# A change to a kernel

A Trainium2 kernel in Tile for eight cores. Each change is traced through the code before it is run; then its result is given, and at the end why.

## The inputs

From the reference program:

~~~python
D_MODEL = 1024
BATCH = 1
SEQ = 2048
DEPTH = 1
N_ATTN_HEADS = 4
ATTN_HEAD_DIM = 64
ATTN_V_DIM = 2 * ATTN_HEAD_DIM
ATTN_WIDTH = N_ATTN_HEADS * ATTN_V_DIM
LRU_WIDTH = D_MODEL - ATTN_WIDTH
LRU_BLOCKS = 8
LRU_BLOCK_DIM = LRU_WIDTH // LRU_BLOCKS
LRU_CONV_WIDTH = 4
LRU_CONV_LEFT = 2
LRU_C = 8.0
N_DIRECTIONS = 2
IN_WIDTH = 3 * ATTN_WIDTH + 2 * LRU_WIDTH
D_FF = 2816
FFN_CONV_WIDTH = 3
FFN_CONV_LEFT = (FFN_CONV_WIDTH - 1) // 2
Q_BLOCK = 128
NORM_EPS = 1e-6
kernel_name = "hymba_diffattn_rglru_convglu_encoder"
_drawn_inputs = setup_float32
def setup_float32(seed: int = 0) -> dict:
    key = jax.random.key(0)
    ks = jax.random.split(key, 24)
    f32 = jnp.float32
    def nrm(k, shape, scale):
        return jax.random.normal(k, shape, f32) * scale
    a0 = jax.random.uniform(ks[12], (DEPTH, N_DIRECTIONS, LRU_WIDTH), f32, 0.9, 0.999)
    s0 = a0 ** (1.0 / LRU_C)
    lru_lambda = jnp.log(s0) - jnp.log1p(-s0)
    return {
        "x": jax.random.normal(ks[0], (BATCH, SEQ, D_MODEL), f32),
        "attn_norm_g": 1.0 + nrm(ks[1], (DEPTH, D_MODEL), 0.02),
        "w_in": nrm(ks[2], (DEPTH, D_MODEL, IN_WIDTH), D_MODEL ** -0.5),
        "lambda_q1": nrm(ks[3], (DEPTH, ATTN_HEAD_DIM), 0.1),
        "lambda_k1": nrm(ks[4], (DEPTH, ATTN_HEAD_DIM), 0.1),
        "lambda_q2": nrm(ks[5], (DEPTH, ATTN_HEAD_DIM), 0.1),
        "lambda_k2": nrm(ks[6], (DEPTH, ATTN_HEAD_DIM), 0.1),
        "subln_g": 1.0 + nrm(ks[7], (DEPTH, ATTN_V_DIM), 0.02),
        "lru_conv_w": nrm(ks[8], (DEPTH, LRU_CONV_WIDTH, LRU_WIDTH), LRU_CONV_WIDTH ** -0.5),
        "lru_conv_b": nrm(ks[9], (DEPTH, LRU_WIDTH), 0.02),
        "lru_w_a": nrm(ks[10], (DEPTH, N_DIRECTIONS, LRU_BLOCKS, LRU_BLOCK_DIM, LRU_BLOCK_DIM), LRU_BLOCK_DIM ** -0.5),
        "lru_b_a": nrm(ks[11], (DEPTH, N_DIRECTIONS, LRU_WIDTH), 0.1),
        "lru_w_x": nrm(ks[13], (DEPTH, N_DIRECTIONS, LRU_BLOCKS, LRU_BLOCK_DIM, LRU_BLOCK_DIM), LRU_BLOCK_DIM ** -0.5),
        "lru_b_x": nrm(ks[14], (DEPTH, N_DIRECTIONS, LRU_WIDTH), 0.1),
        "lru_lambda": lru_lambda,
        "w_out": nrm(ks[15], (DEPTH, D_MODEL, D_MODEL), D_MODEL ** -0.5),
        "ffn_norm_g": 1.0 + nrm(ks[16], (DEPTH, D_MODEL), 0.02),
        "w_up": nrm(ks[17], (DEPTH, D_MODEL, 2 * D_FF), D_MODEL ** -0.5),
        "ffn_conv_w": nrm(ks[18], (DEPTH, FFN_CONV_WIDTH, 2 * D_FF), FFN_CONV_WIDTH ** -0.5),
        "ffn_conv_b": nrm(ks[19], (DEPTH, 2 * D_FF), 0.02),
        "w_down": nrm(ks[20], (DEPTH, D_FF, D_MODEL), D_FF ** -0.5),
        "final_norm_g": 1.0 + nrm(ks[21], (D_MODEL,), 0.02),
    }
def setup_float32(seed=0):
    import zlib
    import numpy as np
    out = dict(_drawn_inputs(seed))
    spreads = {}
    factors = {'lambda_q1': 3.932,
     'lambda_k1': 2.854,
     'lambda_q2': 8.0,
     'subln_g': 5.196,
     'lru_b_a': 5.804,
     'lru_b_x': 4.545,
     'ffn_norm_g': 4.282,
     'ffn_conv_b': 4.373,
     'final_norm_g': 2.746}
    for name, (base, spread) in spreads.items():
        noise = np.random.default_rng([zlib.crc32(name.encode()), seed]).standard_normal(out[name].shape)
        drawn = base * np.exp(spread * noise) if base else spread * noise
        out[name] = __import__('jax').numpy.asarray(drawn.astype(out[name].dtype))
    for name, factor in factors.items():
        out[name] = (out[name] * factor).astype(out[name].dtype)
    return out
def setup_inputs():
    return {k: jnp.asarray(v).astype(jnp.bfloat16) for k, v in setup_float32(0).items()}
~~~

## The kernel

This version passes the check below. Lines that stand in the diff are not repeated here, as marked.

~~~python
import numpy as np
import ml_dtypes
import concourse.bass as bass
import concourse.tile as tile
from concourse import mybir
BF = mybir.dt.bfloat16
F32 = mybir.dt.float32
AF = mybir.ActivationFunctionType
ALU = mybir.AluOpType
AX = mybir.AxisListType
GROUPS = [list(range(8))]
EPS = 1e-6
# ... lines 13 to 19 stand in the diff
    return {
        "lru_conv_w": (None, None, ch),
        "lru_conv_b": (None, ch),
        "lru_w_a": (None, None, ch, None, None),
        "lru_b_a": (None, None, ch),
        "lru_w_x": (None, None, ch, None, None),
        "lru_b_x": (None, None, ch),
        "lru_lambda": (None, None, ch),
    }
def _tables():
# ... lines 30 to 46 stand in the diff
def kernel(tc, ins, outs):
    nc = tc.nc
    with tc.tile_pool(name="sb", bufs=1) as sb, tc.tile_pool(
        name="ps", bufs=1, space=bass.MemoryType.PSUM
# ... lines 51 to 57 stand in the diff
        n = f"{name}_{cnt[0]}"
        return sb.tile(shape, dt, offset=off, name=n, tag=n)
    def P(shape, bank, name, dt=F32):
        cnt[0] += 1
        n = f"{name}_{cnt[0]}"
        return ps.tile(shape, dt, offset=bank * 2048, name=n, tag=n)
    cur = [0]
    def C(shape, dt, name):
        size = int(np.prod(shape[1:])) * (2 if dt == BF else 4)
        size = (size + 31) // 32 * 32
        t = T(shape, dt, cur[0], name)
        cur[0] += size
        return t
    pid = nc.partition_id()
    aug_np, corr_np, sc_np = _tables()
    aug_d = nc.inline_tensor(aug_np, name="aug_tab")
    sc_d = nc.inline_tensor(sc_np, name="sc_tab")
    ct_np = np.concatenate(
# ... lines 76 to 91 stand in the diff
    gatt32 = C([128, 8], F32, "gatt32")
    gffn = C([128, 8], BF, "gffn")
    gffn32 = C([128, 8], F32, "gffn32")
# ... lines 95 to 104 stand in the diff
    wga = C([64, 2, 64], BF, "wga")
    wgx = C([64, 2, 64], BF, "wgx")
    dg = C([64, 4, 128], BF, "dg")
    lq = C([128, 4, 64], BF, "lq")
# ... lines 109 to 228 stand in the diff
            pe.matmul(px[:], dg[:, t, :], xr[:, c * 512 + t : c * 512 + t + 512], start=t == 0, stop=t == 3)
        dve.tensor_scalar(xcb[:, cs], px[:], lpar32[:, 4:5], None, ALU.add)
        for w, i, dst in ((wga, 5, th_r), (wgx, 6, th_i)):
# ... lines 232 to 343 stand in the diff
        dve.scalar_tensor_tensor(tau[:, cs], uu[:, cs], 0.25, tau[:, cs], ALU.add, ALU.mult)
# ... lines 345 to 351 stand in the diff
    dve.tensor_tensor_scan(hh[0:64, :], aa[0:64, :], uu[0:64, :], 0.0, ALU.mult, ALU.add)
    dve.tensor_tensor_scan(
# ... lines 354 to 391 stand in the diff
                        pe.matmul(
                            s[:, jj, 0 : nr * 128], kt, qv[1][:, 0:nr, :], start=True, stop=True,
                            skip_group_check=True,
                        )
                    if nr < 4:
                        pe.matmul(
                            s[:, jj, nr * 128 : 512], kt, qv[0][:, nr:4, :], start=True, stop=not dia,
                            skip_group_check=True,
                        )
                    if dia:
                        pe.matmul(
                            s[:, jj, nr * 128 : nr * 128 + 128], ident, corr, start=False, stop=True,
                            skip_group_check=True,
                        )
                pt = T([128, 2, 512], BF, O_PT + 2 * KB * (npt[0] % 3), "pt")
                npt[0] += 1
                act.activation(pt[:], s[:], AF.Exp, scale=0.125)
                pts.append(pt)
            def pv(jp):
                for jj in range(2):
                    j = 2 * jp + jj
                    for b in range(4):
                        pe.matmul(
                            po[b // 2][:, b % 2, :], pts[jp][:, jj, b * 128 : (b + 1) * 128], V[:, j, :],
                            start=j == 0 and b % 2 == 0, stop=j == 15, skip_group_check=True,
                        )
            scores(0)
            for jp in range(1, 8):
# ... lines 420 to 561 stand in the diff
            cc.wait_inc(recv, 16, acquire=[ev[:]])
        nc.sync.dma_start(
            out=outs[0][0].rearrange("(r t p) n -> t p r n", r=8, t=2)[t], in_=ev[:]
        )
~~~

## The check

Each version is built for the chip and then run in the instruction-level simulator with its race detector on. The run must end, and the outputs must be finite and agree with the reference within bounds. A version can fail by a data race, a semaphore race, a deadlock, NaN or inf, wrong values, a read of memory that it has not written, or a refusal by the build. The simulator fills memory that was never written with NaN and refuses most reads of bytes that still belong to an earlier tile. Tile gives a tile its slot at its first write; tiles of one tag take their slots in the order in which the code first writes them, while other ready work may be reordered; a deadlock over slots is found when the kernel is built. The race detector takes semaphore waits and drains, with what follows from them, as order. Queue order serves between TensorE's matmuls and transposes, except in the row-tile case below; on another engine it does not order a compute instruction's write after an earlier compute instruction's read, whatever the distance. It also counts as data races, when nothing orders them, two engines on one PSUM bank and 32-partition quadrant, reads included; two matmuls from different row tiles of one tiling mode into one bank and quadrant; and two Pool instructions in which different Q7 cores both read or both write the same 16 partitions, the cores being counted from each operand's start partition. A wait on an engine's compute instruction covers its earlier compute instructions. Most reads of SBUF or PSUM bytes last written under another tensor's name are refused, padding included.

## Change 1, to the kernel above

~~~diff
--- before.py
+++ after.py
@@ -13,7 +13,6 @@
 D = 1024
 S = 2048
 DFF = 2816
-NT = 258
 KB = 1024
 def input_shard_spec():
     ch = ("core_a", "core_b", "hbm")
@@ -30,17 +29,18 @@
     bf = ml_dtypes.bfloat16
     t = np.arange(S)
     hi, lo = (t // 128) * 128.0, (t % 128) * 1.0
-    one = np.ones(S)
-    aug = np.zeros((8, 3, 4, S), np.float32)
+    one, zero = np.ones(S), np.zeros(S)
+    aug = np.zeros((8, 3, 5, S), np.float32)
     corr = np.zeros((8, 128, 128), np.float32)
     sc = np.zeros((8, 4), np.float32)
     j = np.arange(128)[:, None]
     i = np.arange(128)[None, :]
     for r in range(8):
         c = 8.0 * 2.0 ** (-2 * (r // 2 + 1))
-        aug[r, 0] = np.stack([-c * hi, -c * lo, one, one])
+        aug[r, 0] = np.stack([-c * hi, -c * lo, one, one, zero])
         aug[r, 1] = -aug[r, 0]
-        aug[r, 2] = np.stack([one, one, c * hi, c * lo])
+        aug[r, 1, 2:4] = -1.0
+        aug[r, 2] = np.stack([one, one, c * hi, c * lo, one])
         corr[r] = -2.0 * c * np.maximum(j - i, 0)
         sc[r] = [1.0 - r % 2, -(r % 2), 0.0 if r == 0 else 1.0, 0.0 if r == 7 else 1.0]
     return aug.astype(bf), corr.astype(bf), sc
@@ -51,7 +51,7 @@
     ) as ps:
         _body(tc, nc, ins, outs, sb, ps)
 def _body(tc, nc, ins, outs, sb, ps):
-    pe, act, dve, pool = nc.tensor, nc.scalar, nc.vector, nc.gpsimd
+    pe, act, dve, pool, sp = nc.tensor, nc.scalar, nc.vector, nc.gpsimd, nc.sync
     cnt = [0]
     def T(shape, dt, off, name):
         cnt[0] += 1
@@ -76,16 +76,10 @@
         [np.broadcast_to(np.eye(128, dtype=np.float32), (8, 128, 128)), corr_np.astype(np.float32)], 2
     ).astype(ml_dtypes.bfloat16)
     ct_d = nc.inline_tensor(np.ascontiguousarray(ct_np), name="ct_tab")
-    O_WOUT = 10 * KB
-    O_WUP = 26 * KB
-    O_A = O_WUP + 44 * KB
-    O_WDN = O_WUP + 88 * KB
-    O_R = O_WDN + 44 * KB
-    x = ins["x"]
+    halo_d = nc.dram_tensor("halo_rows", [8, 2, D], BF)
     ctab = C([128, 256], BF, "ctab")
     ident, corr = ctab[:, 0:128], ctab[:, 128:256]
     ident2t = C([128, 64], BF, "ident2t")
-    ones = C([128, 128], BF, "ones")
     eps = C([128, 2], F32, "eps")
     sct = C([128, 4], F32, "sct")
     gatt = C([128, 8], BF, "gatt")
@@ -95,10 +89,8 @@
     gsub = C([128, 1], BF, "gsub")
     gsub32 = C([128, 1], F32, "gsub32")
     gfin = C([128, D], BF, "gfin")
-    cwf = C([128, 3, 44], BF, "cwf")
-    cwf32 = C([128, 3, 44], F32, "cwf32")
-    cbf = C([128, 44], BF, "cbf")
-    cbf32 = C([128, 44], F32, "cbf32")
+    cwr = C([44, 4, 128], BF, "cwr")
+    cw32 = C([128, 4, 44], F32, "cw32")
     lpar = C([128, 8], BF, "lpar")
     lpar32 = C([128, 8], F32, "lpar32")
     kk = C([128, 6], F32, "kk")
@@ -109,120 +101,192 @@
     lp = C([128, 2, 64], F32, "lp")
     ls = C([128, 4], F32, "ls")
     fac = C([128, 1], F32, "fac")
-    ssq = C([128, 16], F32, "ssq")
-    rst = C([128, 16], F32, "rst")
-    mhalf = C([128, 16], F32, "mhalf")
+    ssq = C([128, 4], F32, "ssq")
+    mhalf = C([128, 4], F32, "mhalf")
     rs = C([128, 16], F32, "rs")
-    fss = C([128, 4], F32, "fss")
+    rso = C([128, 8], F32, "rso")
+    fss = C([128, 8], F32, "fss")
+    hcol = C([128, 8, 2], BF, "hcol")
+    O_WOUT = 9 * KB
     assert cur[0] <= O_WOUT, cur[0]
-    xst = [T([128, 2, D], BF, O_A + 4 * KB * i, "xst") for i in range(8)]
-    win = T([128, 8, 384], BF, O_A + 32 * KB, "win")
-    def load_x(i):
-        nc.sync.dma_start(
-            out=xst[i][:],
-            in_=x[0, i * 256 : (i + 1) * 256, :].rearrange("(t p) n -> p t n", p=128),
-        )
+    O_WUP = O_WOUT + 16 * KB
+    O_WDN = O_WUP + 88 * KB
+    O_R = O_WDN + 44 * KB
+    cur[0] = O_R
+    rQ = C([69, 8, 512], BF, "rQ")
+    QR = C([69, 8, 256], BF, "QR")
+    V = C([128, 16, 129], BF, "V")
+    O_PT = cur[0]
+    cur[0] += 6 * KB
+    oS = [C([128, 8, 128], BF, "oS") for _ in range(2)]
+    cS = [C([128, 8, 128], BF, "cS") for _ in range(2)]
+    yr = C([128, 4, 256], BF, "yr")
+    O_YSD = cur[0]
+    ysd = C([64, 8, 256], BF, "ysd")
+    xm = C([128, 2, D], BF, "xm")
+    O_X2 = cur[0]
+    x2 = C([128, 2, D], F32, "x2")
+    O_TMP = cur[0]
+    rX = T([64, 8, 512], BF, O_X2, "rX")
+    win = T([128, 8, 2560], BF, O_WUP, "win")
+    o = O_WUP + 44 * KB
+    hT = T([128, 8, 256], BF, o, "hT")
+    xs = T([128, 2, D], BF, o + 4 * KB, "xs")
+    junk = T([128, 2, D], BF, o + 8 * KB, "junk")
+    sV = T([128, 8, 2, 129], BF, o + 12 * KB, "sV")
+    o = O_WUP + 66 * KB
+    sX = T([64, 8, 512], BF, o, "sX")
+    sQ = T([64, 8, 512], BF, o + 8 * KB, "sQ")
+    x = ins["x"]
     w_in = ins["w_in"]
-    def wslice(col0, n):
-        return w_in[0, :, bass.ds(col0, n)].rearrange("(k p) c -> p k c", p=128)
     pool.dma_start(out=ctab[:], in_=ct_d[bass.ds(pid, 1), :, :].rearrange("o p f -> p (o f)"))
-    load_x(0)
-    act.dma_start(out=win[:, :, 256:320], in_=wslice(1536 + pid * 64, 64))
-    act.dma_start(out=win[:, :, 320:384], in_=wslice(2048 + pid * 64, 64))
+    for t in range(2):
+        sp.dma_start(out=xm[:, t, :], in_=x[0, bass.ds(pid * 256 + t * 128, 128), :])
     act.dma_start(out=gatt[:], in_=ins["attn_norm_g"][0, :].rearrange("(k p) -> p k", p=128))
-    load_x(1)
-    act.dma_start(out=win[:, :, 0:64], in_=wslice(pid * 64, 64))
-    act.dma_start(out=win[:, :, 64:128], in_=wslice(512 + pid * 64, 64))
-    act.dma_start(out=win[:, :, 128:256], in_=wslice(1024 + (pid // 2) * 128, 128))
-    for i in range(2, 8):
-        load_x(i)
-    o = O_R
-    QL = T([68, S], BF, o, "QL")
-    QR = T([68, S], BF, o + 4 * KB, "QR")
-    K = T([68, S], BF, o + 8 * KB, "K")
-    V = T([128, 16, 129], BF, o + 12 * KB, "V")
-    o += 16 * KB + 128
-    O_PT = o
-    o += 6 * KB
-    oE = T([128, 8, 128], BF, o, "oE")
-    oO = T([128, 8, 130], BF, o + 2 * KB, "oO")
-    ysd = T([64, 8, NT], BF, o + 4 * KB + 64, "ysd")
-    o += 8 * KB + 128
-    cE = T([128, 8, 128], BF, o, "cE")
-    cO = T([128, 8, 130], BF, o + 2 * KB, "cO")
-    yr = T([128, 4, NT], BF, o + 4 * KB + 64, "yr")
-    o += 6 * KB + 256
-    xTm = T([128, 8, NT], BF, o, "xTm")
-    o += 4 * KB + 64
-    x2p = T([128, 8, NT], F32, o, "x2p")
-    o += 8 * KB + 64
-    xr = T([64, S + 3], BF, O_A + 38 * KB, "xr")
-    gg = T([64, S], BF, O_WDN + 4 * KB, "gg")
-    xcb = T([128, S], BF, O_WDN + 8 * KB, "xcb")
-    th_r = T([128, S], F32, O_WDN + 12 * KB, "th_r")
-    th_i = T([128, S], BF, O_WDN + 20 * KB, "th_i")
-    sp = nc.sync
+    def load_win(c0, n):
+        sp.dma_start(
+            out=win[:, :, c0 : c0 + n], in_=w_in[0, :, c0 : c0 + n].rearrange("(k p) c -> p k c", p=128)
+        )
+    for c0 in (1536, 2048, 1792, 2304):
+        load_win(c0, 256)
+    for c0 in (0, 512, 256, 768):
+        load_win(c0, 256)
+    load_win(1024, 512)
+    for t_, i in ((rQ[64:69, :, 0:256], 0), (QR[64:69, :, :], 1), (rQ[64:69, :, 256:512], 2)):
+        pool.dma_start(
+            out=t_, in_=aug_d[bass.ds(pid, 1), i, :, :].rearrange("o r (R t) -> (o r) R t", R=8)
+        )
+    pool.dma_start(out=sct[:], in_=sc_d[bass.ds(pid, 1), :].to_broadcast([128, 4]))
     for d in range(2):
         hs = slice(64 * d, 64 * d + 64)
         sp.dma_start(out=lpar[hs, 7:8], in_=ins["lru_lambda"][:, d, :].rearrange("o c -> c o"))
-    for i, nm in enumerate(("lambda_q1", "lambda_k1", "lambda_q2", "lambda_k2")):
-        sp.dma_start(out=lq[:, i, :], in_=ins[nm][:, :].to_broadcast([128, 64]))
-    for d in range(2):
-        hs = slice(64 * d, 64 * d + 64)
         sp.dma_start(out=lpar[hs, 0:4], in_=ins["lru_conv_w"][0].rearrange("t c -> c t"))
         sp.dma_start(out=lpar[hs, 4:5], in_=ins["lru_conv_b"].rearrange("o c -> c o"))
         sp.dma_start(out=lpar[hs, 5:6], in_=ins["lru_b_a"][:, d, :].rearrange("o c -> c o"))
         sp.dma_start(out=lpar[hs, 6:7], in_=ins["lru_b_x"][:, d, :].rearrange("o c -> c o"))
+    for i, nm in enumerate(("lambda_q1", "lambda_k1", "lambda_q2", "lambda_k2")):
+        sp.dma_start(out=lq[:, i, :], in_=ins[nm][:, :].to_broadcast([128, 64]))
     sp.dma_start(out=wga[:], in_=ins["lru_w_a"][0, :, 0].rearrange("d i j -> i d j"))
     sp.dma_start(out=wgx[:], in_=ins["lru_w_x"][0, :, 0].rearrange("d i j -> i d j"))
-    for t_, i in ((QL, 0), (QR, 1), (K, 2)):
-        pool.dma_start(
-            out=t_[64:68, :], in_=aug_d[bass.ds(pid, 1), i, :, :].rearrange("o r s -> (o r) s")
-        )
-    pool.dma_start(out=sct[:], in_=sc_d[bass.ds(pid, 1), :].to_broadcast([128, 4]))
-    dve.memset(ones[:], 1.0)
+    wout = T([128, 8, D], BF, O_WOUT, "wout")
+    w_out = ins["w_out"]
+    sp.dma_start(out=wout[:, 0:4, :], in_=w_out[0, 0:512, :].rearrange("(k p) n -> p k n", p=128))
+    for r in range(8):
+        sp.dma_start(
+            out=wout[16 * r : 16 * r + 16, 4:8, :],
+            in_=w_out[0, 512 + 64 * r : 576 + 64 * r, :].rearrange("(f p) n -> p f n", p=16),
+        )
+    sp.dma_start(out=gffn[:], in_=ins["ffn_norm_g"][0, :].rearrange("(k p) -> p k", p=128))
+    sp.dma_start(out=gsub[:], in_=ins["subln_g"].rearrange("o p -> p o"))
+    for t in range(3):
+        sp.dma_start(out=cwr[:, t, :], in_=ins["ffn_conv_w"][0, t, :].rearrange("(k p) -> k p", p=128))
+    sp.dma_start(out=cwr[:, 3, :], in_=ins["ffn_conv_b"][0, :].rearrange("(k p) -> k p", p=128))
+    sp.dma_start(out=gfin[:], in_=ins["final_norm_g"].rearrange("(o n) -> o n", o=1).to_broadcast([128, D]))
     dve.memset(eps[:, 0:1], EPS)
     dve.memset(eps[:, 1:2], 1e-18)
     dve.memset(mhalf[:], -0.5)
-    dve.memset(V[:, :, 128:129], 1.0)
-    dve.memset(ysd[:, 7, 256:257], 0.0)
-    dve.memset(ysd[:, 0, 257:258], 0.0)
-    dve.memset(oO[:, 7, 128:129], 0.0)
-    dve.memset(oO[:, 0, 129:130], 0.0)
+    dve.memset(sV[:, :, :, 128:129], 1.0)
+    def rstd(ap, n, width):
+        pool.tensor_scalar(ap, ap, 1.0 / n, EPS, ALU.mult, ALU.add)
+        pool.tensor_tensor(ap, ap, mhalf[:, 0:width], ALU.pow)
+    act.activation(junk[:, 0, :], xm[:, 0, :], AF.Square, accum_out=ssq[:, 0:1])
+    dve.tensor_tensor_reduce(
+        junk[:, 1, :], xm[:, 1, :], xm[:, 1, :], 1.0, 0.0, ALU.mult, ALU.add, ssq[:, 1:2]
+    )
+    dve.tensor_copy(gatt32[:], gatt[:])
+    for t in range(2):
+        rstd(ssq[:, t : t + 1], D, 1)
+        dve.tensor_scalar(xs[:, t, :], xm[:, t, :], ssq[:, t : t + 1], None, ALU.mult)
+        tp = P([128, 8, 128], t, "tp", BF)
+        for k in range(8):
+            pe.transpose(tp[:, k, :], xs[:, t, k * 128 : (k + 1) * 128], ident)
+        dst = hT[:, :, t * 128 : (t + 1) * 128]
+        if t == 0:
+            for k in range(8):
+                act.activation(dst[:, k, :], tp[:, k, :], AF.Copy, scale=gatt32[:, k : k + 1])
+        else:
+            for k in range(8):
+                dve.tensor_scalar(dst[:, k, :], tp[:, k, :], gatt32[:, k : k + 1], None, ALU.mult)
+    nbk = [0]
+    def pbank():
+        nbk[0] += 1
+        return 2 + nbk[0] % 6
+    def pair_proj(base, r, name):
+        pg = P([128, 256], pbank(), name)
+        wv = win[:, :, base : base + 1024].rearrange("p k (two r c) -> p k two r c", two=2, r=8)
+        for k in range(8):
+            pe.matmul(pg[:], wv[:, k, :, r, :], hT[:, k, :], start=k == 0, stop=k == 7)
+        return pg
+    for r in range(8):
+        pg = pair_proj(1536, r, "pg")
+        dve.tensor_copy(sX[:, r, 0:256], pg[0:64, :])
+        act.activation(sX[:, r, 256:512], pg[64:128, :], AF.Gelu_apprx_tanh)
+    with tc.collective(replica_groups=GROUPS, shared_outs=[rX[:]], sems=1) as cc:
+        (recv,) = cc.sems
+        cc.remote_dma_broadcast_einops(rX[:], sX[:], remote_sem=recv, rearrange="R p S c -> S p R c")
+        cc.wait_inc(recv, 16, acquire=[rX[:]])
+    for r in range(8):
+        pq = pair_proj(0, r, "pq")
+        dve.tensor_copy(sQ[:, r, 0:256], pq[0:64, :])
+        act.copy(sQ[:, r, 256:512], pq[64:128, :])
+    with tc.collective(replica_groups=GROUPS, shared_outs=[rQ[0:64]], sems=1) as cc:
+        (recv,) = cc.sems
+        cc.remote_dma_broadcast_einops(rQ[0:64], sQ[:], remote_sem=recv, rearrange="R p S c -> S p R c")
+        cc.wait_inc(recv, 16, acquire=[rQ[0:64]])
+    for t in range(2):
+        pv = P([128, 4, 128], pbank(), "pv")
+        for k in range(8):
+            pe.matmul(
+                pv[:], hT[:, k, t * 128 : (t + 1) * 128], win[:, k, 1024:1536], start=k == 0, stop=k == 7
+            )
+        for c in range(2):
+            (act.copy if c else dve.tensor_copy)(sV[:, c::2, t, 0:128], pv[:])
+    with tc.collective(replica_groups=GROUPS, shared_outs=[V[:]], sems=1) as cc:
+        (recv,) = cc.sems
+        Vr = V[:].rearrange("p (R t) v -> p R (t v)", R=8)
+        cc.remote_dma_broadcast_einops(
+            Vr, sV[:].rearrange("p S t v -> p S (t v)"), remote_sem=recv, rearrange="R p S c -> S p R c"
+        )
+        cc.wait_inc(recv, 16, acquire=[V[:]])
+    dve.tensor_copy(lpar32[:], lpar[:])
+    dve.tensor_scalar(lpar32[:, 5:7], lpar32[:, 5:7], 0.5, None, ALU.mult)
+    for h in range(2):
+        hs = slice(64 * h, 64 * h + 64)
+        dve.tensor_copy(ident2t[hs, :], ident[hs, hs])
+        for t in range(4):
+            dve.tensor_scalar(dg[:, t, hs], ident[0:64, 0:64], lpar32[0:64, t : t + 1], None, ALU.mult)
+    dve.tensor_copy(kk[:, 0:1], lpar[:, 7:8])
+    dve.tensor_tensor(lp[:], lq[:, 0:4:2, :], lq[:, 1:4:2, :], ALU.mult)
+    dve.tensor_reduce(ls[:, 0:2], lp[:], AX.X, ALU.add)
+    act.activation(kk[:, 1:2], kk[:, 0:1], AF.Abs)
+    act.activation(kk[:, 1:2], kk[:, 1:2], AF.Exp, scale=-1.0)
+    act.activation(kk[:, 1:2], kk[:, 1:2], AF.Ln, bias=1.0)
+    act.activation(ls[:, 2:4], ls[:, 0:2], AF.Exp)
+    dve.tensor_scalar(kk[:, 2:3], kk[:, 0:1], -1.0, 0.0, ALU.mult, ALU.max)
+    dve.tensor_tensor(kk[:, 3:4], kk[:, 1:2], kk[:, 2:3], ALU.add)
+    dve.tensor_scalar(kk[:, 4:5], kk[:, 3:4], -4.0, None, ALU.mult)
+    dve.tensor_scalar(kk[:, 5:6], kk[:, 3:4], 4.0, None, ALU.mult)
+    dve.tensor_tensor(ls[:, 0:1], ls[:, 2:3], ls[:, 3:4], ALU.subtract)
+    dve.tensor_scalar(ls[:, 1:2], ls[:, 0:1], 0.2, None, ALU.add)
+    dve.scalar_tensor_tensor(fac[:], ls[:, 1:2], sct[:, 1:2], sct[:, 0:1], ALU.mult, ALU.add)
+    kneg, kpos = kk[:, 4:5], kk[:, 5:6]
+    xr = T([64, S + 3], BF, O_WDN, "xr")
+    xcb = T([128, S], BF, O_WDN + 5 * KB, "xcb")
+    th_r = T([128, S], F32, O_WDN + 9 * KB, "th_r")
+    th_i = T([128, S], BF, O_WDN + 17 * KB, "th_i")
+    aa = T([128, S], F32, O_WDN + 21 * KB, "aa")
+    tau = T([128, S], BF, O_WDN + 29 * KB, "tau")
+    uu = T([128, S], BF, O_WDN + 33 * KB, "uu")
+    O_LT = O_WDN + 37 * KB
+    hh = T([128, S], BF, O_WDN + 9 * KB, "hh")
     dve.memset(xr[:, 0:2], 0.0)
     dve.memset(xr[:, S + 2 : S + 3], 0.0)
-    dve.tensor_copy(gatt32[:], gatt[:])
-    for cs in (slice(256, 384), slice(0, 256)):
-        for k in range(8):
-            dve.tensor_scalar(win[:, k, cs], win[:, k, cs], gatt32[:, k : k + 1], None, ALU.mult)
-    def lru_params():
-        dve.tensor_copy(lpar32[:], lpar[:])
-        dve.tensor_scalar(lpar32[:, 5:7], lpar32[:, 5:7], 0.5, None, ALU.mult)
-        for h in range(2):
-            hs = slice(64 * h, 64 * h + 64)
-            dve.tensor_copy(ident2t[hs, :], ident[hs, hs])
-            for t in range(4):
-                dve.tensor_scalar(dg[:, t, hs], ident[0:64, 0:64], lpar32[0:64, t : t + 1], None, ALU.mult)
-        dve.tensor_copy(kk[:, 0:1], lpar[:, 7:8])
-        dve.tensor_tensor(lp[:], lq[:, 0:4:2, :], lq[:, 1:4:2, :], ALU.mult)
-        dve.tensor_reduce(ls[:, 0:2], lp[:], AX.X, ALU.add)
-        act.activation(kk[:, 1:2], kk[:, 0:1], AF.Abs)
-        act.activation(kk[:, 1:2], kk[:, 1:2], AF.Exp, scale=-1.0)
-        act.activation(kk[:, 1:2], kk[:, 1:2], AF.Ln, bias=1.0)
-        act.activation(ls[:, 2:4], ls[:, 0:2], AF.Exp)
-        dve.tensor_scalar(kk[:, 2:3], kk[:, 0:1], -1.0, 0.0, ALU.mult, ALU.max)
-        dve.tensor_tensor(kk[:, 3:4], kk[:, 1:2], kk[:, 2:3], ALU.add)
-        dve.tensor_scalar(kk[:, 4:5], kk[:, 3:4], -4.0, None, ALU.mult)
-        dve.tensor_scalar(kk[:, 5:6], kk[:, 3:4], 4.0, None, ALU.mult)
-        dve.tensor_tensor(ls[:, 0:1], ls[:, 2:3], ls[:, 3:4], ALU.subtract)
-        dve.tensor_scalar(ls[:, 1:2], ls[:, 0:1], 0.2, None, ALU.add)
-        dve.scalar_tensor_tensor(fac[:], ls[:, 1:2], sct[:, 1:2], sct[:, 0:1], ALU.mult, ALU.add)
-    kneg, kpos = kk[:, 4:5], kk[:, 5:6]
+    dve.tensor_copy(xr[:, 2 : S + 2].rearrange("p (R t) -> p R t", R=8), rX[:, :, 0:256])
     nmm = [0]
     def mmbank():
         nmm[0] += 1
         return 2 + nmm[0] % 2
-    def lru_gates(c):
+    for c in range(4):
         cs = slice(c * 512, (c + 1) * 512)
         px = P([128, 512], mmbank(), "px")
         for t in range(4):
@@ -232,112 +296,6 @@
             pr = P([128, 512], mmbank(), "pr")
             pe.matmul(pr[:], w[:].rearrange("i d j -> i (d j)"), xcb[0:64, cs], start=True, stop=True)
             act.activation(dst[:, cs], pr[:], AF.Tanh, bias=lpar32[:, i : i + 1], scale=0.5)
-        gx = gg[:, cs]
-        z = T([64, 512], F32, O_WDN + 2 * KB * (c % 2), "gz")
-        pool.tensor_tensor(z[:], gx, gx, ALU.mult)
-        pool.tensor_scalar(z[:], z[:], 0.044715, 1.0, ALU.mult, ALU.add)
-        pool.tensor_tensor(z[:], z[:], gx, ALU.mult)
-        act.activation(z[:], z[:], AF.Tanh, scale=0.7978845608028654)
-        dve.scalar_tensor_tensor(gx, z[:], 1.0, gx, ALU.add, ALU.mult)
-    for c in range(4):
-        hT = T([128, 8, 512], BF, O_WDN + 24 * KB + 8 * KB * (c % 2), "hT")
-        for i in (2 * c, 2 * c + 1):
-            for t in range(2):
-                tt = 2 * i + t
-                junk = T([128, D], BF, O_WDN + 40 * KB + 2 * KB * (tt % 2), "junk")
-                if tt % 4 == 3:
-                    dve.tensor_tensor_reduce(
-                        junk[:], xst[i][:, t, :], xst[i][:, t, :], 1.0, 0.0, ALU.mult, ALU.add,
-                        ssq[:, tt : tt + 1],
-                    )
-                else:
-                    act.activation(junk[:], xst[i][:, t, :], AF.Square, accum_out=ssq[:, tt : tt + 1])
-            sl = slice(2 * i, 2 * i + 2)
-            pool.tensor_scalar(rst[:, sl], ssq[:, sl], 1.0 / D, EPS, ALU.mult, ALU.add)
-            pool.tensor_tensor(rst[:, sl], rst[:, sl], mhalf[:, sl], ALU.pow)
-            for t in range(2):
-                tt = 2 * i + t
-                dve.tensor_scalar(
-                    xst[i][:, t, :], xst[i][:, t, :], rst[:, tt : tt + 1], None, ALU.mult
-                )
-                tp = P([128, 8, 128], tt % 2, "tp", BF)
-                for k in range(8):
-                    pe.transpose(tp[:, k, :], xst[i][:, t, k * 128 : (k + 1) * 128], ident)
-                q = tt % 4
-                dst = hT[:, :, q * 128 : (q + 1) * 128]
-                if tt % 2:
-                    act.copy(dst, tp[:])
-                else:
-                    dve.tensor_copy(dst, tp[:])
-        cs = slice(c * 512, (c + 1) * 512)
-        pg = P([128, 512], mmbank(), "pg")
-        for k in range(8):
-            pe.matmul(pg[:], win[:, k, 256:384], hT[:, k, :], start=k == 0, stop=k == 7)
-        dve.tensor_copy(xr[:, 2 + c * 512 : 2 + (c + 1) * 512], pg[0:64, :])
-        act.copy(gg[:, cs], pg[64:128, :])
-        pq = P([128, 512], mmbank(), "pq")
-        for k in range(8):
-            pe.matmul(pq[:], win[:, k, 0:128], hT[:, k, :], start=k == 0, stop=k == 7)
-        act.copy(QL[0:64, cs], pq[0:64, :])
-        dve.tensor_copy(K[0:64, cs], pq[64:128, :])
-        pool.tensor_copy(QR[0:64, cs], QL[0:64, cs])
-        pv = P([128, 4, 128], mmbank(), "pv")
-        for q in range(4):
-            for k in range(8):
-                pe.matmul(
-                    pv[:, q, :], hT[:, k, q * 128 : (q + 1) * 128], win[:, k, 128:256],
-                    start=k == 0, stop=k == 7,
-                )
-        dve.tensor_copy(V[:, 4 * c : 4 * c + 4, 0:128], pv[:])
-        if c == 1:
-            lru_params()
-        if c >= 1:
-            lru_gates(c - 1)
-    lru_gates(3)
-    wout = T([128, 8, D], BF, O_WOUT, "wout")
-    w_out = ins["w_out"]
-    nc.sync.dma_start(out=wout[:, 0:4, :], in_=w_out[0, 0:512, :].rearrange("(k p) n -> p k n", p=128))
-    for r in range(8):
-        nc.sync.dma_start(
-            out=wout[16 * r : 16 * r + 16, 4:8, :],
-            in_=w_out[0, 512 + 64 * r : 576 + 64 * r, :].rearrange("(f p) n -> p f n", p=16),
-        )
-    wup = []
-    for q in range(4):
-        w = T([128, 2, 2 * DFF], BF, O_WUP + 22 * KB * q, "wup")
-        nc.sync.dma_start(
-            out=w[:], in_=ins["w_up"][0, q * 256 : (q + 1) * 256, :].rearrange("(k p) n -> p k n", p=128)
-        )
-        wup.append(w)
-    xm = T([128, 2, D], BF, O_WDN + 40 * KB, "xm")
-    nc.sync.dma_start(out=xm[:], in_=x[0, bass.ds(pid * 256, 256), :].rearrange("(t p) n -> p t n", p=128))
-    with nc.allow_non_contiguous_dma(reason="halo"):
-        pool.dma_start(
-            out=xTm[:, :, 256:257],
-            in_=x[0, bass.ds((pid * 256 + 256) % S, 1), :].rearrange("t (k p) -> p k t", p=128),
-        )
-        pool.dma_start(
-            out=xTm[:, :, 257:258],
-            in_=x[0, bass.ds((pid * 256 + S - 1) % S, 1), :].rearrange("t (k p) -> p k t", p=128),
-        )
-        pool.dma_start(out=gffn[:], in_=ins["ffn_norm_g"][0, :].rearrange("(k p) -> p k", p=128))
-        pool.dma_start(out=gsub[:], in_=ins["subln_g"].rearrange("o p -> p o"))
-        for t in range(3):
-            pool.dma_start(out=cwf[:, t, :], in_=ins["ffn_conv_w"][0, t, :].rearrange("(k p) -> p k", p=128))
-        pool.dma_start(out=cbf[:], in_=ins["ffn_conv_b"][0, :].rearrange("(k p) -> p k", p=128))
-    pool.dma_start(out=gfin[:], in_=ins["final_norm_g"].rearrange("(o n) -> o n", o=1).to_broadcast([128, D]))
-    pool.tensor_copy(gffn32[:], gffn[:])
-    pool.tensor_scalar(gsub32[:], gsub[:], 0.8, None, ALU.mult)
-    pool.tensor_copy(cwf32[:], cwf[:])
-    pool.tensor_copy(cbf32[:], cbf[:])
-    aa = T([128, S], F32, O_WDN + 24 * KB, "aa")
-    tau = T([128, S], BF, O_WDN + 32 * KB, "tau")
-    uu = T([128, S], BF, O_WDN + 36 * KB, "uu")
-    hh = T([128, S], BF, O_WDN + 12 * KB, "hh")
-    def lbank():
-        return mmbank()
-    for c in range(4):
-        cs = slice(c * 512, (c + 1) * 512)
         act.activation(aa[:, cs], th_r[:, cs], AF.Exp, bias=kneg, scale=kneg)
         act.activation(tau[:, cs], th_r[:, cs], AF.Tanh, bias=kpos, scale=kpos)
         dve.scalar_tensor_tensor(uu[:, cs], aa[:, cs], 0.25, aa[:, cs], ALU.mult, ALU.mult)
@@ -345,7 +303,7 @@
         dve.scalar_tensor_tensor(th_i[:, cs], th_i[:, cs], 1.0, xcb[:, cs], ALU.add, ALU.mult)
     for c in range(4):
         cs = slice(c * 512, (c + 1) * 512)
-        lt = T([128, 512], F32, O_WDN + 2 * KB * (c % 2), "lt")
+        lt = T([128, 512], F32, O_LT + 2 * KB * (c % 2), "lt")
         act.activation(lt[:], tau[:, cs], AF.Ln, bias=eps[:, 1:2])
         act.activation(tau[:, cs], lt[:], AF.Exp, scale=0.5)
         dve.tensor_tensor(uu[:, cs], tau[:, cs], th_i[:, cs], ALU.mult)
@@ -354,38 +312,43 @@
         hh[64:128, ::-1], aa[64:128, ::-1], uu[64:128, ::-1], 0.0, ALU.mult, ALU.add
     )
     for c in range(4):
-        py = P([64, 512], lbank(), "py")
+        py = P([64, 2, 256], mmbank(), "py")
         pe.matmul(py[:], ident2t[:], hh[:, c * 512 : (c + 1) * 512], start=True, stop=True)
-        dve.scalar_tensor_tensor(
-            ysd[:, 2 * c : 2 * c + 2, 0:256],
-            py[:].rearrange("p (r t) -> p r t", r=2), 0.5,
-            gg[:, c * 512 : (c + 1) * 512].rearrange("p (r t) -> p r t", r=2),
-            ALU.mult, ALU.mult,
-        )
-    pool.tensor_copy(ysd[:, 0:7, 256:257], ysd[:, 1:8, 0:1])
-    pool.tensor_copy(ysd[:, 1:8, 257:258], ysd[:, 0:7, 255:256])
+        dve.tensor_tensor(
+            ysd[:, 2 * c : 2 * c + 2, :], py[:], rX[:, 2 * c : 2 * c + 2, 256:512], ALU.mult
+        )
     with tc.collective(replica_groups=GROUPS, shared_outs=[yr[:]], sems=1) as cc:
         (recv,) = cc.sems
-        n = cc.remote_dma_broadcast_einops(
+        cc.remote_dma_broadcast_einops(
             yr[:], ysd[:], remote_sem=recv, rearrange="R (f p) S c -> S (R p) f c", sizes=dict(f=4)
         )
         cc.wait_inc(recv, 16, acquire=[yr[:]])
+    wup = []
+    for q in range(4):
+        w = T([128, 2, 2 * DFF], BF, O_WUP + 22 * KB * q, "wup")
+        for k in range(2):
+            r0 = (2 * q + k) * 128
+            sp.dma_start(out=w[:, k, :], in_=ins["w_up"][0, r0 : r0 + 128, :])
+        wup.append(w)
+    wdn = [T([128, 11, D], BF, O_WDN + 22 * KB * q, "wdn") for q in range(2)]
+    def load_wdn(q):
+        sp.dma_start(
+            out=wdn[q][:], in_=ins["w_down"][0, q * 1408 : (q + 1) * 1408, :].rearrange("(k p) n -> p k n", p=128)
+        )
+    dve.tensor_copy(QR[0:64, :, :], rQ[0:64, :, 0:256])
     npt = [0]
     def attn(par):
-        ob = (oE, oO)[par]
         for hf in range(2):
             blocks = [par + 2 * (4 * hf + b) for b in range(4)]
-            qv = [
-                q[:].rearrange("p (r two t) -> p r two t", two=2, t=128)[:, 4 * hf : 4 * hf + 4, par, :]
-                for q in (QL, QR)
-            ]
+            ts = slice(par * 128, par * 128 + 128)
+            qv = [rQ[:, 4 * hf : 4 * hf + 4, ts], QR[:, 4 * hf : 4 * hf + 4, ts]]
             po = [P([128, 2, 129], 6 + b, "po") for b in range(2)]
             pts = []
             def scores(jp):
                 s = P([128, 2, 512], 4 * (1 - jp % 2), "s")
                 for jj in range(2):
                     j = 2 * jp + jj
-                    kt = K[:, j * 128 : (j + 1) * 128]
+                    kt = rQ[:, jp, 256 + jj * 128 : 384 + jj * 128]
                     nr = sum(1 for b in blocks if b < j)
                     dia = j in blocks
                     if nr:
@@ -420,142 +383,147 @@
                 scores(jp)
                 pv(jp - 1)
             pv(7)
+            g0 = (par * 2 + hf) * 4
+            for b in range(2):
+                dve.reciprocal(rs[:, g0 + 2 * b : g0 + 2 * b + 2], po[b][:, :, 128:129])
+            dve.tensor_scalar(rs[:, g0 : g0 + 4], rs[:, g0 : g0 + 4], fac[:, 0:1], None, ALU.mult)
             for b in range(4):
-                g = (par * 2 + hf) * 4 + b
-                dve.reciprocal(rs[:, g : g + 1], po[b // 2][:, b % 2, 128:129])
-            gs = slice((par * 2 + hf) * 4, (par * 2 + hf) * 4 + 4)
-            dve.tensor_scalar(rs[:, gs], rs[:, gs], fac[:, 0:1], None, ALU.mult)
-            on = T([128, 4, 128], BF, o, "onrm")
-            for b in range(4):
-                g = (par * 2 + hf) * 4 + b
                 dve.tensor_scalar(
-                    on[:, b, :], po[b // 2][:, b % 2, 0:128], rs[:, g : g + 1], None, ALU.mult
+                    oS[par][:, 4 * hf + b, :], po[b // 2][:, b % 2, 0:128], rs[:, g0 + b : g0 + b + 1], None, ALU.mult
                 )
-            pt2 = P([128, 4, 128], lbank(), "pt2", BF)
-            for b in range(4):
-                pe.transpose(pt2[:, b, :], on[:, b, :], ident)
-            dve.tensor_copy(ob[:, 4 * hf : 4 * hf + 4, 0:128], pt2[:])
+        with tc.collective(replica_groups=GROUPS, shared_outs=[cS[par][:]], sems=1) as cc:
+            (recv,) = cc.sems
+            cc.remote_dma_broadcast_einops(
+                cS[par][:], oS[par][:], remote_sem=recv, rearrange="R p S c -> S p R c"
+            )
+            cc.wait_inc(recv, 16, acquire=[cS[par][:]])
+    hf1 = T([128, 8, 128], BF, O_TMP, "hf1")
+    hf2 = T([128, 8, 134], BF, O_YSD, "hf2")
+    hsr = []
+    def mix(t):
+        ob = O_WDN + 22 * KB + 7 * KB * t
+        od = T([128, 4, 128], BF, ob, "od")
+        osq = T([128, 4, 128], BF, ob + KB, "osq")
+        onT = T([128, 4, 128], BF, ob + 2 * KB, "onT")
+        hs = T([128, D], BF, ob + 3 * KB, "hs")
+        xq = T([128, D], BF, ob + 5 * KB, "xq")
+        dve.tensor_tensor(od[:], cS[t][:, 0:8:2, :], cS[t][:, 1:8:2, :], ALU.add)
+        ro = rso[:, 4 * t : 4 * t + 4]
+        for h in range(4):
+            dve.tensor_tensor_reduce(
+                osq[:, h, :], od[:, h, :], od[:, h, :], 1.0, 0.0, ALU.mult, ALU.add, ro[:, h : h + 1]
+            )
+        rstd(ro, 128, 4)
+        for h in range(4):
+            dve.tensor_scalar(od[:, h, :], od[:, h, :], ro[:, h : h + 1], None, ALU.mult)
+        tq = P([128, 4, 128], 2, "tq", BF)
+        for h in range(4):
+            pe.transpose(tq[:, h, :], od[:, h, :], ident)
+        dve.tensor_scalar(onT[:], tq[:], gsub32[:, 0:1], None, ALU.mult)
+        px2 = P([128, 2, 512], 2, "px2")
+        ts = slice(t * 128, (t + 1) * 128)
+        for h in range(2):
+            for f in range(8):
+                lhs = yr[:, f, ts] if f < 4 else onT[:, f - 4, :]
+                pe.matmul(
+                    px2[:, h, :], lhs, wout[:, (f + 4) % 8, h * 512 : (h + 1) * 512], start=f == 0, stop=f == 7
+                )
+        for h in range(2):
+            hsl = slice(h * 512, (h + 1) * 512)
+            dve.tensor_tensor(x2[:, t, hsl], px2[:, h, :], xm[:, t, hsl], ALU.add)
+        ss = fss[:, t : t + 1]
+        dve.tensor_tensor_reduce(xq[:], x2[:, t, :], x2[:, t, :], 1.0, 0.0, ALU.mult, ALU.add, ss)
+        rstd(ss, D, 1)
+        dve.tensor_scalar(hs[:], x2[:, t, :], ss, None, ALU.mult)
+        hsr.append(hs)
+        tp = P([128, 8, 128], 2, "tpn", BF)
+        for k in range(8):
+            pe.transpose(tp[:, k, :], hs[:, k * 128 : (k + 1) * 128], ident)
+        for k in range(8):
+            g = gffn32[:, k : k + 1]
+            if t == 0:
+                dve.tensor_scalar(hf1[:, k, :], tp[:, k, :], g, None, ALU.mult)
+            else:
+                dve.tensor_scalar(hf2[:, k, 5:133], tp[:, k, :], g, None, ALU.mult)
     attn(0)
-    with tc.collective(replica_groups=GROUPS, shared_outs=[cE[:]], sems=1) as cc:
-        (recv,) = cc.sems
-        cc.remote_dma_broadcast_einops(cE[:], oE[:], remote_sem=recv, rearrange="R p S c -> S p R c")
-        cc.wait_inc(recv, 16, acquire=[cE[:]])
+    pc = P([128, 4, 44], 2, "pc", BF)
+    for i in range(4):
+        pe.transpose(pc[:, i, :], cwr[:, i, :], ident[0:44, 0:44])
+    dve.tensor_copy(cw32[:], pc[:])
+    dve.tensor_copy(gffn32[:], gffn[:])
+    dve.tensor_scalar(gsub32[:], gsub[:], 0.8, None, ALU.mult)
+    mix(0)
+    load_wdn(0)
     attn(1)
-    pool.tensor_copy(oO[:, 0:7, 128:129], oE[:, 1:8, 0:1])
-    pool.tensor_copy(oO[:, 1:8, 129:130], oO[:, 0:7, 127:128])
-    with tc.collective(replica_groups=GROUPS, shared_outs=[cO[:]], sems=1) as cc:
-        (recv,) = cc.sems
-        cc.remote_dma_broadcast_einops(cO[:], oO[:], remote_sem=recv, rearrange="R p S c -> S p R c")
-        cc.wait_inc(recv, 16, acquire=[cO[:]])
-    wdn = T([128, 22, D], BF, O_WDN, "wdn")
-    for q in range(2):
-        nc.sync.dma_start(
-            out=wdn[:, 11 * q : 11 * q + 11, :],
-            in_=ins["w_down"][0, q * 1408 : (q + 1) * 1408, :].rearrange("(k p) n -> p k n", p=128),
-        )
-    for t in range(2):
-        tp = P([128, 8, 128], lbank(), "tpm", BF)
-        for k in range(8):
-            pe.transpose(tp[:, k, :], xm[:, t, k * 128 : (k + 1) * 128], ident)
-        dve.tensor_copy(xTm[:, :, t * 128 : (t + 1) * 128], tp[:])
-    for d in range(8):
-        pw = P([128, NT], lbank(), "pw")
-        for f in range(4):
-            pe.matmul(pw[:], wout[:, 4 + f, d * 128 : (d + 1) * 128], yr[:, f, :], start=f == 0, stop=f == 3)
-        dve.tensor_tensor(x2p[:, d, :], pw[:], xTm[:, d, :], ALU.add)
-    oc = O_R
-    od = T([128, 4, NT], BF, oc, "od")
-    osq = T([128, 4, NT], BF, oc + 2 * KB + 64, "osq")
-    orr = T([128, 4, NT], F32, oc + 4 * KB + 128, "orr")
-    onn = T([128, 4, NT], BF, oc + 8 * KB + 256, "onn")
-    x2 = T([128, 8, NT], BF, oc + 12 * KB, "x2")
-    nb = [0]
-    def bank():
-        nb[0] += 1
-        return nb[0] % 8
-    for piece, n0, n in ((cE, 0, 128), (cO, 128, 130)):
-        cs = slice(n0, n0 + n)
-        dve.tensor_tensor(od[:, :, cs], piece[:, 0:8:2, :], piece[:, 1:8:2, :], ALU.add)
-        act.activation(osq[:, :, cs], od[:, :, cs], AF.Square)
-        for hh2 in range(2):
-            pss = P([128, 2, n], bank(), "pss")
-            pe.matmul(pss[:], ones[:], osq[:, 2 * hh2 : 2 * hh2 + 2, cs], start=True, stop=True)
-            act.activation(
-                orr[:, 2 * hh2 : 2 * hh2 + 2, cs], pss[:], AF.Ln, bias=eps[:, 0:1], scale=1.0 / 128
+    gt1 = T([128, 22, 128], BF, O_R, "gt1")
+    gt2 = T([128, 22, 132], BF, O_R + 6 * KB, "gt2")
+    nfb = [0]
+    def up(hsrc, n, gt, g0):
+        m = n - 2
+        for f in range(22):
+            nfb[0] += 1
+            i = nfb[0]
+            pu = P([128, 2, n], (0, 1, 4, 5)[i % 4], "pu")
+            ac = T([128, 2, 132], F32, O_PT + 1056 * (i % 4), "ac")
+            gl = T([128, 132], BF, O_PT + 4224 + 264 * (i % 4), "gl")
+            for half in range(2):
+                fi = f + 22 * half
+                for k in range(8):
+                    pe.matmul(
+                        pu[:, half, :], wup[k // 2][:, k % 2, fi * 128 : (fi + 1) * 128], hsrc[:, k, :],
+                        start=k == 0, stop=k == 7,
+                    )
+                a = ac[:, half, 0:m]
+                act.activation(
+                    a, pu[:, half, 1 : m + 1], AF.Identity, bias=cw32[:, 3, fi : fi + 1], scale=cw32[:, 1, fi : fi + 1]
+                )
+                dve.scalar_tensor_tensor(a, pu[:, half, 0:m], cw32[:, 0, fi : fi + 1], a, ALU.mult, ALU.add)
+                dve.scalar_tensor_tensor(a, pu[:, half, 2:n], cw32[:, 2, fi : fi + 1], a, ALU.mult, ALU.add)
+            act.activation(gl[:, 0:m], ac[:, 0, 0:m], AF.Gelu_apprx_tanh)
+            dve.tensor_tensor(gt[:, f, g0 : g0 + m], gl[:, 0:m], ac[:, 1, 0:m], ALU.mult)
+    up(hf1, 128, gt1, 1)
+    mix(1)
+    with tc.collective(replica_groups=GROUPS, shared_outs=[halo_d[:, :, :]], sems=2) as cc:
+        for i, src in enumerate((hsr[0][0:1, :], hsr[1][127:128, :])):
+            cc.remote_dma_broadcast_einops(
+                halo_d[:, i, :], src, remote_sem=cc.sems[i], repeat="R p c -> S (R p) c"
             )
-        act.activation(orr[:, :, cs], orr[:, :, cs], AF.Exp, scale=-0.5)
-        dve.scalar_tensor_tensor(onn[:, :, cs], od[:, :, cs], gsub32[:, 0:1], orr[:, :, cs], ALU.mult, ALU.mult)
-        for d in range(8):
-            pw = P([128, n], bank(), "pw2")
-            for f in range(4):
-                pe.matmul(
-                    pw[:], wout[:, f, d * 128 : (d + 1) * 128], onn[:, f, cs], start=f == 0, stop=f == 3
-                )
-            dve.tensor_tensor(x2[:, d, cs], pw[:], x2p[:, d, cs], ALU.add)
-    x2q = T([128, 8, NT], BF, oc + 24 * KB, "x2q")
-    act.activation(x2q[:], x2[:], AF.Square)
-    pn = P([128, NT], bank(), "pn")
-    for d in range(8):
-        pe.matmul(pn[:], ones[:], x2q[:, d, :], start=d == 0, stop=d == 7)
-    rn = T([128, NT], F32, oc + 17 * KB, "rn")
-    act.activation(rn[:], pn[:], AF.Ln, bias=eps[:, 0:1], scale=1.0 / D)
-    act.activation(rn[:], rn[:], AF.Exp, scale=-0.5)
-    hf_ = T([128, 8, NT], BF, oc + 19 * KB, "hf")
-    for d in range(8):
+            cc.wait_inc(cc.sems[i], 16, acquire=[halo_d[:, i, :]])
+    with nc.allow_non_contiguous_dma(reason="halo"):
+        sp.dma_start(
+            out=hcol[:, :, 0], in_=halo_d[bass.ds((pid + 7) % 8, 1), 1, :].rearrange("o (k p) -> p (o k)", p=128)
+        )
+        sp.dma_start(
+            out=hcol[:, :, 1], in_=halo_d[bass.ds((pid + 1) % 8, 1), 0, :].rearrange("o (k p) -> p (o k)", p=128)
+        )
+    for i, col in ((0, 0), (1, 133)):
         dve.scalar_tensor_tensor(
-            hf_[:, d, 1:258], x2[:, d, 0:257], gffn32[:, d : d + 1], rn[:, 0:257], ALU.mult, ALU.mult
-        )
-        dve.scalar_tensor_tensor(
-            hf_[:, d, 0:1], x2[:, d, 257:258], gffn32[:, d : d + 1], rn[:, 257:258], ALU.mult, ALU.mult
-        )
-    dve.tensor_scalar(hf_[:, :, 0:1], hf_[:, :, 0:1], sct[:, 2:3], None, ALU.mult)
-    dve.tensor_scalar(hf_[:, :, 257:258], hf_[:, :, 257:258], sct[:, 3:4], None, ALU.mult)
-    gt = T([128, 22, 256], BF, oc + 24 * KB, "gt")
-    nfb = [0]
-    O_ACC = oc + 36 * KB
-    for f in range(22):
-        res = []
-        for half in range(2):
-            fi = f + 22 * half
-            nfb[0] += 1
-            pu = P([128, NT], nfb[0] % 4, "pu")
-            for k in range(8):
-                pe.matmul(
-                    pu[:], wup[k // 2][:, k % 2, fi * 128 : (fi + 1) * 128], hf_[:, k, :], start=k == 0, stop=k == 7
-                )
-            ac = T([128, 256], F32, O_ACC + KB * (nfb[0] % 6), "ac")
-            act.activation(
-                ac[:], pu[:, 1:257], AF.Identity, bias=cbf32[:, fi : fi + 1], scale=cwf32[:, 1, fi : fi + 1]
-            )
-            dve.scalar_tensor_tensor(ac[:], pu[:, 0:256], cwf32[:, 0, fi : fi + 1], ac[:], ALU.mult, ALU.add)
-            dve.scalar_tensor_tensor(ac[:], pu[:, 2:258], cwf32[:, 2, fi : fi + 1], ac[:], ALU.mult, ALU.add)
-            res.append(ac)
-        act.activation(res[0][:], res[0][:], AF.Gelu_apprx_tanh)
-        dve.tensor_tensor(gt[:, f, :], res[0][:], res[1][:], ALU.mult)
-    for t in range(2):
-        ts = slice(t * 128, (t + 1) * 128)
-        pd = P([128, 2, 512], 4 + 2 * t, "pd")
+            hf2[:, :, col], hcol[:, :, i], sct[:, 2 + i : 3 + i], gffn32[:], ALU.mult, ALU.mult
+        )
+    dve.tensor_copy(hf2[:, :, 1:3], hf1[:, :, 0:2])
+    dve.tensor_copy(hf2[:, :, 3:5], hf1[:, :, 126:128])
+    load_wdn(1)
+    up(hf2, 134, gt2, 0)
+    pool.tensor_copy(gt1[:, :, 0:128:127], gt2[:, :, 0:4:3])
+    for t in (1, 0):
+        gsrc = gt2[:, :, 4:132] if t else gt1
+        pd = P([128, 2, 512], 6 if t else 2, "pd")
+        xo = T([128, D], F32, O_WUP + 4 * KB * t, "xo")
+        jk = T([128, D], BF, O_WUP + 8 * KB + 2 * KB * t, "jk")
+        fin = T([128, D], BF, O_WUP + 12 * KB + 2 * KB * t, "fin")
+        ev = T([128, 8, D], BF, O_WUP + 20 * KB + 16 * KB * t, "ev")
+        fs = fss[:, 2 + 3 * t : 5 + 3 * t]
         for h in range(2):
-            for dd in range(4):
-                d = 4 * h + dd
-                pe.matmul(
-                    pd[:, h, dd * 128 : (dd + 1) * 128], x2[:, d, ts], ident, start=dd == 0, stop=False,
-                    skip_group_check=True,
-                )
+            hsl = slice(h * 512, (h + 1) * 512)
             for f in range(22):
                 pe.matmul(
-                    pd[:, h, :], gt[:, f, ts], wdn[:, f, h * 512 : (h + 1) * 512], start=False, stop=f == 21,
-                    skip_group_check=True,
+                    pd[:, h, :], gsrc[:, f, :], wdn[f // 11][:, f % 11, hsl], start=f == 0, stop=f == 21
                 )
-        jk = T([128, D], BF, O_WUP + 4 * KB * t, "jk")
-        fin = T([128, D], BF, O_WUP + 8 * KB + 4 * KB * t, "fin")
-        ev = T([128, 8, D], BF, O_WUP + 20 * KB + 16 * KB * t, "ev")
-        act.activation(jk[:], pd[:].rearrange("p a b -> p (a b)"), AF.Square, accum_out=fss[:, t : t + 1])
-        pool.tensor_scalar(fss[:, t : t + 1], fss[:, t : t + 1], 1.0 / D, EPS, ALU.mult, ALU.add)
-        pool.tensor_tensor(fss[:, t : t + 1], fss[:, t : t + 1], mhalf[:, 0:1], ALU.pow)
-        dve.scalar_tensor_tensor(
-            fin[:], pd[:].rearrange("p a b -> p (a b)"), fss[:, t : t + 1], gfin[:], ALU.mult, ALU.mult
-        )
+            dve.tensor_tensor(xo[:, hsl], pd[:, h, :], x2[:, t, hsl], ALU.add)
+            act.activation(jk[:, hsl], xo[:, hsl], AF.Square, accum_out=fs[:, h : h + 1])
+        dve.tensor_tensor(fs[:, 2:3], fs[:, 0:1], fs[:, 1:2], ALU.add)
+        rstd(fs[:, 2:3], D, 1)
+        dve.scalar_tensor_tensor(fin[:], xo[:], fs[:, 2:3], gfin[:], ALU.mult, ALU.mult)
         with tc.collective(replica_groups=GROUPS, shared_outs=[ev[:]], sems=1) as cc:
             (recv,) = cc.sems
             cc.remote_dma_broadcast_einops(ev[:], fin[:], remote_sem=recv, repeat="R p f -> S p R f")
~~~

### Trace

1. Hunks in the diff's order.
- Tables: `NT` goes, `aug` gains a fifth row.
- Constants: `ones`, `cwf`, `cbf`, `rst` go; `cwr`, `cw32`, `rso`, `hcol`, DRAM `halo_d` come; `O_WOUT` is 9 KB.
- Head: each core projects only its own 256 tokens; `rX`, `rQ[0:64]` and `V` arrive by three collectives.
- LRU: hand-written gelu goes, the 0.5 goes, `aa`/`tau` join the gate loop.
- `wup`, `wdn` loads move; `ysd`, `yr` lose halo columns.
- Attention: K=69 operands in `rQ`/`QR`, batched reciprocal, one collective per parity.
- Tail: token-major `mix(t)`, `up` run twice, halo rows through DRAM, `pd` without the identity matmuls.

2. Does the fifth `aug` row alter scores? Rows are 0 in table 0, -0 in table 1, 1 in table 2, so the product is 0. `aug[r, 1, 2:4] = -1.0` restates what the negation left. The DMA view `(o r) R t` is [5,8,256], matching `rQ[64:69, :, 0:256]`, `QR[64:69]` and `rQ[64:69, :, 256:512]`. Values are unchanged.

3. Space. Constants through `gsub32` total 896; `gfin` 2944; `cwr` 3968; `cw32` 4672; `lpar`, `lpar32`, `kk` 4768; `wga`, `wgx` 5280; `dg` 6304; `lq` 6816; `lp` 7328; the nine small tiles end at 7616, below 9216. `O_WUP` = 25 KB, `O_WDN` = 113 KB, `O_R` = 157 KB = 160768. Then `rQ` ends 168960, `QR` 173056, `V` 177184 (= `O_PT`), pt area 183328, `oS` 187424, `cS` 191520, `yr` 193568, `ysd` 197664, `xm` 201760, `x2` 209952, and `hf1` 212000. The SBUF page of the Trainium skill gives about 208 KiB usable, about 212,800: about 800 bytes remain. The old `onrm` ended at 212608, higher.

4. Overlaps. `win` takes `O_WUP`+0..40 KB; `hT` 44, `xs` 48, `junk` 52, `sV` 56..60.1, `sX` 66..74, `sQ` 74..82. These are disjoint, and all lie under `wup`, which is first written after the `yr` collective in code order. `rX` is 8192 bytes at `O_X2`; its last reader is the `ysd` multiply, before `mix(0)` first writes `x2`. `hh` at 9 KB covers `th_r`, whose last read is in the gate loop. The `mix` temporaries cover `O_WDN`+22..36 KB; `wdn[1]` is first written by `load_wdn(1)`, after the halo sends that read `hsr`. `gt1` (5632 bytes) and `gt2` (6144..11952) stay inside `rQ`+`QR` (12288), after `attn(1)`. No live pair remains.

5. Projection. `wv[:, k, :, r, :]` is columns base+64r and base+512+64r, 128 in all. r=0: 1536..1599 and 2048..2111; r=7: 1984..2047 and 2496..2559. The nine `load_win` calls cover 0..2559. The stationary operand is a two-level free pattern [128,2,64]; a legal element-step pattern, though the printed code has no earlier instance. `sX[:, r, 0:256]` takes `pg[0:64]`, and the gate half takes `pg[64:128]`. `sV[:, c::2, t, 0:128]` sends head h to cores 2h and 2h+1, with ones in column 128.

6. Norm. `ssq[:, t]` is filled by ACT or DVE, then `rstd` runs on Pool with `mhalf[:, 0:1]`, memset earlier. `tp` holds 8×128 bf16 = 2048 bytes, one bank. `AF.Copy` with a [128,1] scale is within what the ScalarE page gives an ACTIVATE.

7. Collectives. `sX` "p S c" to `rX` "p R c" agrees, as does `V` with 258 merged elements. `yr` keeps partition 16R+p, channel 64R+16f+p, matching the `wout` rows. Each waits for 16 as the old ones did, in the same order on every core.

8. LRU. Old: py·0.5·g(1+tanh); new: py·gelu(g); equal. `xr` columns 0:2, 2:S+2 and S+2 are all written. `py` [64,2,256] takes a flat 512-element moving operand; element counts agree.

9. Attention. `kt` = `rQ[:, jp, 256+128jj : 384+128jj]` is block 2jp+jj of core jp. Queries `rQ[:, 4hf:4hf+4, ts]` are blocks par+2(4hf+b). `QR[0:64]` is copied from `rQ` before use. Scores use banks 4-5 and 0-1, `po` 6 and 7. Is the batched `reciprocal` legal? The output is [128,2] and the input `po[b][:, :, 128:129]` is [128,2,1]: equal counts, unequal ranks. The Trainium skill states no rank rule, so this stays a small builder risk. With g0 = 0, 4, 8, 12 the `rs` columns 0..15 are used once each.

10. `mix`. `od` adds even and odd cores, `rso[:, 4t:4t+4]` gets four head sums, and `gsub32` scales by partition after the transpose, where the partition is v. `px2` takes `yr` with `wout` 4..7, then `onT` with 0..3. Each `h` has its own bank (2, 3), so one group's start cannot clear the other's bits. `gffn32` and `gsub32` are written before `mix(0)`. `pc` transposes 44 bf16 columns at 88-byte steps: even count, word aligned, as the PSUM page asks.

11. `up`. First trip i=1: bank 1, `ac` at `O_PT`+1056, `gl` at +4224+264. Last slot i%4=3 ends at 5280 of 6144. Do the 264-byte steps matter, not being multiples of 32? Real extents are disjoint; rounding to 288 would overlap the next slot's first 24 bytes and can only add a wait, since each `gl` is read only in bytes it wrote. Whether the builder accepts such an offset is unprinted. Two halves share one bank: half 1's `start` clears bits after half 0 has finished, leaving its data. ACT's read beside PE's write there is ordered by Tile's tracking of one bank within a tile.

12. Halo arithmetic. `hf2`: 0 left halo, 1:3 = `hf1` 0,1; 3:5 = `hf1` 126,127; 5:133 tile 1; 133 right halo. All 134 columns are written. Output 0 centres on token 0, output 3 on token 127 with neighbours 126 and 128; outputs 1 and 2 are finite and never used. `gt1[:, :, 0:128:127]` takes 0 and 3; 1..126 come from `up(hf1, 128, gt1, 1)`. Tile 1 uses 4:132. Left halo reads core pid-1 entry 1 (token row 127 of tile 1), right reads pid+1 entry 0; the edge masks are `sct` 2 and 3.

13. `halo_d` ordering. The two sends use separate semaphores, and each wait acquires `halo_d[:, i, :]` before the `sp` reads in code order. Is a plain DRAM tensor followed through `acquire`? It is named in both `shared_outs` and `acquire`, which is what links the read to the wait; the builder's tracking itself is not printed.

14. End. `pd` uses banks 6-7 and 2-3. `xo`, `jk`, `fin` and `ev` are disjoint inside the freed `wup`: 0..8, 8..12, 12..16, 20..52 KB. `fs` is columns 5:8 or 2:5 of eight.

15. Weighing. No fault is certain. The riskiest new access is the `halo_d` read, closed by `cc.wait_inc(cc.sems[i], 16, acquire=[halo_d[:, i, :]])`. Remaining doubts are builder rules: operand ranks, the 264-byte offsets, a DRAM destination. A pass is expected; a refusal by the build would be the next most likely result.

Verdict before the run: it passes the check (chance of passing: 69 in 100).

### Result

The version was refused by the build.

~~~text
AssertionError: matmul: the stationary operand (lhsT) lowers to [[20480, 128], [512, 2], [1, 64]], which must be a [K, M] pattern with exactly one free dimension (got 3 dims including the partition dim); slice or rearrange lhsT so its free dims merge (the compiler back end: "RHS AP can only have one free dimension")
~~~

## Why change 1 failed

Another version passed the same check. Against the failing version:

~~~diff
--- before.py
+++ after.py
@@ -211,24 +211,29 @@
     def pbank():
         nbk[0] += 1
         return 2 + nbk[0] % 6
-    def pair_proj(base, r, name):
+    def proj(c0, name):
         pg = P([128, 256], pbank(), name)
-        wv = win[:, :, base : base + 1024].rearrange("p k (two r c) -> p k two r c", two=2, r=8)
         for k in range(8):
-            pe.matmul(pg[:], wv[:, k, :, r, :], hT[:, k, :], start=k == 0, stop=k == 7)
+            pe.matmul(pg[:], win[:, k, c0 : c0 + 128], hT[:, k, :], start=k == 0, stop=k == 7)
         return pg
-    for r in range(8):
-        pg = pair_proj(1536, r, "pg")
-        dve.tensor_copy(sX[:, r, 0:256], pg[0:64, :])
-        act.activation(sX[:, r, 256:512], pg[64:128, :], AF.Gelu_apprx_tanh)
+    for m in range(4):
+        pg = proj(1536 + 128 * m, "pxr")
+        for e in range(2):
+            dve.tensor_copy(sX[:, 2 * m + e, 0:256], pg[64 * e : 64 * e + 64, :])
+        pg = proj(2048 + 128 * m, "pgr")
+        for e in range(2):
+            act.activation(sX[:, 2 * m + e, 256:512], pg[64 * e : 64 * e + 64, :], AF.Gelu_apprx_tanh)
     with tc.collective(replica_groups=GROUPS, shared_outs=[rX[:]], sems=1) as cc:
         (recv,) = cc.sems
         cc.remote_dma_broadcast_einops(rX[:], sX[:], remote_sem=recv, rearrange="R p S c -> S p R c")
         cc.wait_inc(recv, 16, acquire=[rX[:]])
-    for r in range(8):
-        pq = pair_proj(0, r, "pq")
-        dve.tensor_copy(sQ[:, r, 0:256], pq[0:64, :])
-        act.copy(sQ[:, r, 256:512], pq[64:128, :])
+    for m in range(4):
+        pg = proj(128 * m, "pq")
+        for e in range(2):
+            dve.tensor_copy(sQ[:, 2 * m + e, 0:256], pg[64 * e : 64 * e + 64, :])
+        pg = proj(512 + 128 * m, "pk")
+        for e in range(2):
+            act.copy(sQ[:, 2 * m + e, 256:512], pg[64 * e : 64 * e + 64, :])
     with tc.collective(replica_groups=GROUPS, shared_outs=[rQ[0:64]], sems=1) as cc:
         (recv,) = cc.sems
         cc.remote_dma_broadcast_einops(rQ[0:64], sQ[:], remote_sem=recv, rearrange="R p S c -> S p R c")
@@ -465,7 +470,7 @@
             i = nfb[0]
             pu = P([128, 2, n], (0, 1, 4, 5)[i % 4], "pu")
             ac = T([128, 2, 132], F32, O_PT + 1056 * (i % 4), "ac")
-            gl = T([128, 132], BF, O_PT + 4224 + 264 * (i % 4), "gl")
+            gl = T([128, 132], BF, O_PT + 4224 + 288 * (i % 4), "gl")
             for half in range(2):
                 fi = f + 22 * half
                 for k in range(8):
~~~

The build stops at `pe.matmul(pg[:], wv[:, k, :, r, :], hT[:, k, :], ...)` in `pair_proj`. The stationary operand is a view of `win`, whose row is 8·2560 = 20480 elements. `rearrange("p k (two r c) -> p k two r c", two=2, r=8)` on 1024 columns gives c = 64, and one `two` step is 8·64 = 512. With `k` and `r` fixed, the view has 128 partitions, two groups 512 apart, and 64 adjacent columns: `[[20480, 128], [512, 2], [1, 64]]`, exactly the message. The two free dimensions could merge only if the outer step were 64.

The rule is the message's: lhsT must be [K, M] with one free dimension. The numbers fit both bases and every `r`; likely the first call, `pair_proj(1536, 0, "pg")`, raised it.

The repair's `win[:, k, c0 : c0 + 128]` is one run of 128 columns. It projects one kind for two target cores at a time and splits the result by PSUM partitions, `pg[64 * e : 64 * e + 64, :]`. Four trips of two projections replace eight trips, and the same `sX` and `sQ` slots are filled. This cures the fault. The earlier passing kernel gathered its columns by DMA into `win[:, :, 256:320]` and `win[:, :, 320:384]`, so `win[:, k, 256:384]` was already one run.

On a chip. The build refuses this version, so no program exists and nothing reaches a chip.

The trace in hindsight. Step 5 stood on the exact line and called it "a legal element-step pattern, though the printed code has no earlier instance". It took the general operand rule, that later dims are element steps, for the rule on a weight load, and closed on that. Step 15 kept only a vague doubt about "operand ranks"; step 9 spent it on `reciprocal`, which the passing version keeps.

The printed code held a hint: the gate matmul merges its stationary operand, `w[:].rearrange("i d j -> i (d j)")`, while moving operands such as `osq[:, 2 * hh2 : 2 * hh2 + 2, cs]` stay multi-dimensional. Writing out `wv` as step and count would have shown 512 against 64.

Step 11 said padding to 288 "can only add a wait"; the passing version spaces `gl` by 288. Whether the 264-byte spacing fails was not run. Step 3's "nine small tiles" are eight; its total of 7616 is right.

To carry over. When a change replaces a contiguous weight slice by a rearranged view, write the matmul's lhsT out as step and count pairs and check that its free dims merge into one; a multi-dimensional moving operand being accepted says nothing about the stationary one.
